# A change to a kernel

A Trainium2 kernel in raw Bass. Each change is traced through the code before it is run; then its result is given, and at the end why.

## The inputs

From the reference program:

~~~python
D_MODEL = 1024
BATCH = 1
SEQ = 512
DEPTH = 2
DEC_BATCH = 8
DEC_SEQ = 8
PAST_LEN = 2048
PAGE_SIZE = 128
N_HEADS = D_MODEL // 64
QK_NOPE = 64
QK_ROPE = 32
V_HEAD = 64
KV_LORA = D_MODEL // 4
Q_LORA = 3 * D_MODEL // 4
LATENT = KV_LORA + QK_ROPE
ROPE_THETA = 10000.0
ATTN_SCALE = (QK_NOPE + QK_ROPE) ** -0.5
Q_BLOCK = 128
D_POOL = D_MODEL
POOL_WINDOWS = (2, 4, 8, 16)
N_POOL_GROUPS = 4
POOL_GW = D_POOL // N_POOL_GROUPS
POOL_CTX = 15
D_FF = ((8 * D_MODEL // 3 + 127) // 128) * 128
CONV_W = 3
N_IN = Q_LORA + KV_LORA + QK_ROPE + D_POOL + 2 * D_MODEL
EPS = 1e-6
kernel_name = 'hybrid_pool_mla_convffn_decoder_step'
_drawn_inputs = setup_inputs
def setup_inputs(seed: int = 0) -> dict:
    key = jax.random.key(seed)
    ks = iter(list(jax.random.split(key, 32)))
    def nrm(shape, scale=1.0):
        return jax.random.normal(next(ks), shape, jnp.float32) * scale
    def gain(shape):
        return 1.0 + nrm(shape, 0.01)
    n_pages = PAST_LEN // PAGE_SIZE
    n_used = DEC_BATCH * n_pages
    n_phys = n_used + n_used // 4
    return {
        'x_prompt': nrm((BATCH, SEQ, D_MODEL)),
        'x_sample': nrm((DEC_BATCH, DEC_SEQ, D_MODEL)),
        'cache_latent': nrm((DEPTH, n_phys, PAGE_SIZE, LATENT)),
        'state_pool': nrm((DEPTH, DEC_BATCH, POOL_CTX, D_POOL)),
        'state_conv': nrm((DEPTH, DEC_BATCH, CONV_W - 1, 2 * D_FF)),
        'page_table': jax.random.permutation(next(ks), n_phys)[:n_used].reshape(DEC_BATCH, n_pages).astype(jnp.int32),
        'c_prompt': nrm((BATCH, D_MODEL)),
        'c_sample': nrm((DEC_BATCH, D_MODEL)),
        'w_ada': nrm((DEPTH, D_MODEL, 6 * D_MODEL), 0.5 * D_MODEL ** -0.5),
        'b_ada': nrm((DEPTH, 6 * D_MODEL), 0.01),
        'g_attn': gain((DEPTH, D_MODEL)),
        'w_in': nrm((DEPTH, D_MODEL, N_IN), D_MODEL ** -0.5),
        'g_q': gain((DEPTH, Q_LORA)),
        'w_uq': nrm((DEPTH, Q_LORA, N_HEADS * (QK_NOPE + QK_ROPE)), Q_LORA ** -0.5),
        'g_kv': gain((DEPTH, KV_LORA)),
        'w_uk': nrm((DEPTH, KV_LORA, N_HEADS, QK_NOPE), KV_LORA ** -0.5),
        'w_uv': nrm((DEPTH, KV_LORA, N_HEADS, V_HEAD), KV_LORA ** -0.5),
        'w_pool': nrm((DEPTH, N_POOL_GROUPS, POOL_GW, POOL_GW), POOL_GW ** -0.5),
        'pool_scale': gain((DEPTH, D_POOL)),
        'w_out': nrm((DEPTH, D_MODEL, D_MODEL), D_MODEL ** -0.5),
        'g_ffn': gain((DEPTH, D_MODEL)),
        'w_up': nrm((DEPTH, D_MODEL, 2 * D_FF), D_MODEL ** -0.5),
        'w_conv': nrm((DEPTH, CONV_W, 2 * D_FF), CONV_W ** -0.5),
        'b_conv': nrm((DEPTH, 2 * D_FF), 0.01),
        'w_down': nrm((DEPTH, D_FF, D_MODEL), D_FF ** -0.5),
        'g_final': gain((D_MODEL,)),
    }
def setup_inputs(seed=0):
    import zlib
    import numpy as np
    out = dict(_drawn_inputs(seed))
    spreads = {}
    factors = {'cache_latent': 4.098,
     'b_ada': 3.213,
     'g_attn': 5.98,
     'g_q': 27.622,
     'g_kv': 27.04,
     'pool_scale': 24.2,
     'g_ffn': 19.848,
     'b_conv': 22.733,
     'g_final': 30.28}
    for name, (base, spread) in spreads.items():
        noise = np.random.default_rng([zlib.crc32(name.encode()), seed]).standard_normal(out[name].shape)
        drawn = base * np.exp(spread * noise) if base else spread * noise
        out[name] = jnp.asarray(drawn.astype(out[name].dtype))
    for name, factor in factors.items():
        out[name] = (out[name] * factor).astype(out[name].dtype)
    return out
~~~

## The kernel

This version passes the check below. Parts that the changes do not touch are left out, as marked.

~~~python
import numpy as np
import concourse.bass as bass
from concourse import mybir
F32 = mybir.dt.float32
F32R = mybir.dt.float32r
I32 = mybir.dt.int32
ALU = mybir.AluOpType
ACT = mybir.ActivationFunctionType
AX = mybir.AxisListType
D = 1024
DEPTH = 2
TP, NB, NS = 512, 8, 8
TS = NB * NS
T = TP + TS
# ... lines 15 to 17 left out
NH, DN, DR, DV = 16, 64, 32, 64
KVL, QL = 256, 768
LAT = KVL + DR
SCALE = float((DN + DR) ** -0.5)
WINDOWS = (2, 4, 8, 16)
CTX = 15
DF = 2816
EPS = 1e-6
KD, KQ, KF = D // 128, QL // 128, DF // 128
# ... lines 27 to 31 left out
NC = 1 + NB
U_CQ, U_KV, U_KR, U_U = 0, 6, 8, 10
U_QN, U_QR, U_POOL, U_GB, U_UK, U_UV, U_OUT, U_UP, U_DOWN, UNITS = 18, 26, 30, 42, 50, 52, 54, 62, 106, 130
ADA = 6 * KD
C_KR, C_U, C_G = QL + KVL, QL + KVL + DR, QL + KVL + DR + D
P_GA, P_GF, P_PS, P_BA, P_GQ, P_GK, P_ALL = 0, 8, 16, 24, 72, 78, 80
class Signal:
    def __init__(self, sem, per_layer, ahead=0):
        self.sem, self.per_layer, self.ahead = sem, per_layer, ahead
    def at(self, l, k):
        return l * self.per_layer + (k + self.ahead)
def build(nc, A, O):
    base = 16512
# ... lines 45 to 51 left out
    raw = keep("raw", [128, 2, 1024])
# ... lines 53 to 60 left out
    par = keep("par", [128, P_ALL])
    convp = keep("convp", [128, 2, 2 * 2 * KF])
    conv_prev = keep("conv_prev", [128, 2 * NB, 2 * KF])
    mod = keep("mod", [128, 6 * KD, NC])
    gain1 = keep("gain1", [128, KD, NC])
    gain2 = keep("gain2", [128, KD, NC])
    cond = keep("cond", [128, KD, 32])
# ... lines 68 to 72 left out
    sumsq = keep("sumsq", [128, T])
    rinv = keep("rinv", [128, T])
    tmp = keep("tmp", [128, 2, T])
# ... lines 76 to 82 stand in the diff
    a = arena + 2 * KD * B
# ... lines 84 to 90 left out
    y0_at = a
# ... lines 92 to 100 left out
    q_at = a
# ... lines 102 to 104 left out
    end_at = a
    rope = at("rope", [128, 2, T], a)
    a += 2 * B
# ... lines 108 to 119 stand in the diff
    pool_rows = at("pool_rows", [128, 2, 2, 512], q_at + 8 * 135 * 4 + 64)
    lat_rows = at("lat_rows", [128, 5, LAT], q_at + 12608)
# ... lines 122 to 139 left out
    olatT = at("olatT", [128, KC, NH, NB, NS], q_at + 8192)
    olat = at("olat", [128, KVL], q_at + 16384)
# ... lines 142 to 148 stand in the diff
    a += 2 * KF * B
# ... lines 150 to 163 left out
    PS = nc.alloc_psum_tensor("PS", [128, 8, 512], F32)
    def signal(name, per_layer=0, ahead=0):
        return Signal(nc.alloc_semaphore(name), per_layer, ahead)
# ... lines 167 to 173 left out
    unit_used = signal("unit_used", UNITS, 2)
    N_TILE = dict(qkv=10, u=8, uq=12, pool=8, g=16, uk=8, uv=4, out=8, up=44, down=8)
    full = {k: signal(f"full_{k}", N_TILE[k]) for k in ("pool", "uk", "uv")}
    free = {k: signal(f"free_{k}", n, 2) for k, n in N_TILE.items()}
# ... lines 178 to 181 left out
    y_out = [signal("y_out0"), signal("y_out1")]
# ... lines 183 to 190 stand in the diff
    ssum, ssum_p, root = signal("ssum", 4), signal("ssum_p", 4), signal("root", 4)
    scaled, affine, h_tile = signal("scaled", 2 * KD), signal("affine", 2 * KD), signal("h_tile", 2 * KD, 4)
# ... lines 193 to 210 left out
    z_in, zconv, silud, prod = signal("z_in", 44), signal("zconv", 44, 2), signal("silud", KF), signal("prod", KF)
# ... lines 212 to 221 stand in the diff
        @block.sync
        def _(sp):
            sp.dma_start(rows_in[:, 0:4, :], A["x_prompt"][0].rearrange("(n p) d -> p n d", p=128)).then_inc(x_in.sem, 16)
            sp.dma_start(rows_in[0:TS, 4, :], A["x_sample"].rearrange("b s d -> (b s) d")).then_inc(x_in.sem, 16)
            for dst, src in ((ident, "ident"), (ones, "ones"), (causal, "causal"), (causal_s, "causal_s")):
                sp.dma_start(dst[:], A[src]).then_inc(const_in.sem, 16)
            sp.dma_start(ramp[:].rearrange("p a b -> p (a b)"), A["ramp"]).then_inc(const_in.sem, 16)
# ... lines 229 to 232 left out
            def unit(l, u, slot, dst, src):
                sp.wait_ge(lo_ready.sem, lo_ready.at(l, u - 1))
                sp.dma_start(dst, src).then_inc(loaded[slot].sem, 16)
            def square(l, w, u0, n, col0):
                with sp.Fori(0, n // 2) as i:
                    for s in range(2):
                        unit(l, u0 + 2 * i + s, s, raw[:, s].rearrange("p (k n) -> p k n", k=8),
                             w[bass.ds(l, 1), :, bass.ds(col0 + 256 * i + 128 * s, 128)]
# ... lines 241 to 253 stand in the diff
                wc = A["w_conv"][bass.ds(l, 1)].rearrange("a c (n p) -> (a c n) p", p=128)
                sp.dma_start(rows[0:88, 1, :], wc[0:88]).then_inc(par_in.sem, 16)
                sp.dma_start(rows[0:44, 2, :], wc[88:132]).then_inc(par_in.sem, 16)
                sp.dma_start(rows[44:88, 2, :], A["b_conv"][bass.ds(l, 1)].rearrange("a (n p) -> (a n) p", p=128)).then_inc(par_in.sem, 16)
# ... lines 258 to 260 left out
                spl = A["state_pool"][bass.ds(l, 1)].rearrange("a b r (n p) -> (a b r n) p", p=128)
# ... lines 262 to 276 stand in the diff
                        dst = raw[:, s, 0:768].rearrange("p (k h n) -> p k h n", k=KQ, h=2)
# ... lines 278 to 281 left out
                with sp.Fori(0, 2) as i:
                    for s in range(2):
                        dst = raw[:, s, 0:768].rearrange("p (k h n) -> p k h n", k=KQ, h=4)
# ... lines 285 to 321 left out
                sp.dma_start(wuv[:], A["w_uv"][bass.ds(l, 1)].rearrange("a (k p) h n -> p (a k) (h n)", p=128)).then_inc(wuv_in.sem, 16)
# ... lines 323 to 326 left out
                with sp.Fori(0, KF) as j:
# ... lines 328 to 340 stand in the diff
                pieces = loads_before(u + 4) - loads_before(u + 2) if not isinstance(i, int) else 0
                act.wait_ge(loaded[slot].sem, 16 * (l * LOADS + loads_before(u + 2) + pieces * i))
                act.wait_ge(unit_used.sem, unit_used.at(l, u + 2 * i - 1))
                nc.scalar.activation(whi[:, slot], raw[:, slot], ACT.Copy).then_inc(hi_ready.sem, 1)
            for phase in ("qkv", "u", "uq", "g", "uk", "uv", "up"):
                act.sem_inc(free[phase].sem, 2)
            act.sem_inc(ada_ev.sem, 2)
# ... lines 348 to 361 left out
            def norm_squares(l):
                with act.Fori(0, KD // 2) as i:
                    for s in range(2):
                        act.wait_ge(sq_used.sem, sq_used.at(l, 2 * i + s - 1))
                        nc.scalar.activation(tmp[:, s, :], x[:, bass.ds(2 * i + s, 1), :].rearrange("p a b -> p (a b)"), ACT.Square).then_inc(sq.sem, 1)
# ... lines 367 to 369 left out
            def norm_affine(l, k, gain, shift):
                with act.Fori(0, KD // 4) as i:
                    for s in range(4):
                        act.wait_ge(scaled.sem, scaled.at(l, KD * k + 4 * i + s + 1))
                        nc.scalar.activation(xn[:, s, 0:TP], xn[:, s, 0:TP], ACT.Identity,
                                             bias=mod[:, bass.ds(shift + 4 * i + s, 1), 0:1].rearrange("p a b -> p (a b)"),
# ... lines 376 to 378 left out
            def tiles(l, u0, n, evac):
                def pair(i):
                    for s in range(2):
                        act.wait_ge(unit_used.sem, unit_used.at(l, 2 * i + (u0 + s + 1)))
                        hi(l, u0 + s + 2 + (2 * i if isinstance(i, int) else 0), 0 if isinstance(i, int) else i, s)
                        evac(2 * i + s, s)
                if n > 2:
                    with act.Fori(0, n // 2 - 1) as i:
                        pair(i)
                pair(n // 2 - 1)
# ... lines 389 to 428 stand in the diff
                    nc.scalar.activation(ue[:, CTX:CTX + HT], PS[:, b, 0:HT], ACT.Copy)
# ... lines 430 to 439 stand in the diff
                    nc.scalar.activation(lat_rows[0:m, n, :], PS[0:m, 4 + n % 2, 0:LAT], ACT.Copy).then_inc(lat_ev.sem, 1)
# ... lines 441 to 480 left out
                for c in range(KC):
                    for g in range(2):
                        for h8 in range(8):
                            last = nc.scalar.activation(qlat[:, c, :, 2 * h8 + g, :], PS[:, 4 + 2 * c + g, 64 * h8:64 * h8 + 64].rearrange("p (b s) -> p b s", b=NB), ACT.Copy)
                last.then_inc(qlat_ev.sem, 1)
                def prompt_head(i, j):
                    h = 4 * i + j
                    for qb in range(4):
                        act.wait_ge(smax.sem, smax.at(l, 4 * h + qb + 1))
                        o = 64 * qb * (qb + 1)
                        nc.scalar.activation(prob[:, o:o + 128 * (qb + 1)], PS[:, qb, 0:128 * (qb + 1)], ACT.Exp,
                                             bias=softm[:, 4 + qb:5 + qb], scale=SCALE, accum_out=softm[:, 8 + qb:9 + qb]).then_inc(expd.sem, 1)
# ... lines 493 to 597 left out
                for n in range(11):
                    act.wait_ge(cl_T.sem, cl_T.at(l, n + 1))
                    nc.scalar.activation(conv_rows[:, 512 * n:512 * n + 512], PS[0:2 * NC, 4 + n % 4, :], ACT.Copy).then_inc(cl_ev.sem, 1)
# ... lines 601 to 612 stand in the diff
                act.wait_ge(fin_T.sem, n + 1)
# ... lines 614 to 617 left out
                dst = O["y_p"][0, 128 * n:128 * n + 128, :] if n < 4 else O["y_s"].rearrange("b s d -> (b s) d")
                act.dma_start(dst, y_rows[0:m, n % 2, :]).then_inc(y_out[n % 2].sem, 16)
# ... lines 620 to 624 left out
        def _(pool):
# ... lines 626 to 630 left out
            def norm_rests(l, k):
                for f in range(KD):
                    pool.wait_ge(affine.sem, affine.at(l, KD * k + f + 1))
                    nc.gpsimd.tensor_tensor(h_lo[:, f, :], xn[:, f % 4, :], h_hi[:, f, :].bitcast(F32), ALU.subtract).then_inc(h_tile.sem, 1)
            def head_parts(p, s, j):
                pool.sem_inc(passed[4], 1)
                nc.gpsimd.tensor_copy(q96[DN:96, s, :], qr[32 * j:32 * j + 32, bass.ds(p[0], 1), 0:TP].rearrange("p a b -> p (a b)"))
# ... lines 638 to 644 stand in the diff
                with pool.Fori(1, U_OUT // 2) as i:
# ... lines 646 to 650 left out
                pool.wait_ge(free["uv"].sem, free["uv"].at(l, 4))
# ... lines 652 to 673 left out
        def _(dve):
# ... lines 675 to 679 left out
            def over_tokens(ap):
                return ap.unsqueeze(2).broadcast_to([128, NB, NS])
            v.memset(eps[:], EPS).then_inc(eps_set.sem, 1)
            v.memset(cond[:], 0.0).then_inc(cond_zero.sem, 1)
            for g in (sq_used, gated, zconv, free["pool"], free["out"], free["down"]):
                dve.sem_inc(g.sem, 2)
            dve.sem_inc(mod_ev.sem, 2)
            for readout in (o_done, kt_d, spt_d, act_ready, x_new):
                dve.sem_inc(readout.sem, 1)
            def add_squares(l, k, f, s):
                if not (isinstance(f, int) and f == 0):
                    v.drain()
                dve.wait_ge(sq.sem, sq.at(l, f + (KD * k + 1)))
                if isinstance(f, int) and f == 0:
                    v.tensor_copy(sumsq[:], tmp[:, s, :]).then_inc(sq_used.sem, 1)
                else:
                    v.tensor_tensor(sumsq[:], sumsq[:], tmp[:, s, :], ALU.add).then_inc(sq_used.sem, 1)
            def sum_squares(l):
                add_squares(l, 0, 0, 0)
                add_squares(l, 0, 1, 1)
                with dve.Fori(1, KD // 2) as i:
                    add_squares(l, 0, 2 * i, 0)
                    add_squares(l, 0, 2 * i + 1, 1)
                v.drain().then_inc(ssum.sem, 1)
            def inverse_rms(l, sums):
                dve.wait_ge(root.sem, root.at(l, sums + 1))
                v.reciprocal(rinv[:], rinv[:])
                v.drain()
# ... lines 708 to 718 left out
            def residual(l, phase, gate, u0, units, m, s):
                dve.wait_ge(unit_used.sem, unit_used.at(l, u0 + units * (m + 1)))
                xm = flat(x[:, bass.ds(m, 1), :])
                g = mod[:, bass.ds(m + gate, 1), :].rearrange("p a b -> p (a b)")
                gated_s = rinv[:, TS * s:TS * s + TS]
                t = by_seq(gated_s)
                v.scalar_tensor_tensor(xm[:, 0:HT], PS[:, 2 * s, 0:HT], g[:, 0:1], xm[:, 0:HT], ALU.mult, ALU.add)
                v.scalar_tensor_tensor(xm[:, HT:TP], PS[:, 2 * s + 1, 0:TP - HT], g[:, 0:1], xm[:, HT:TP], ALU.mult, ALU.add)
                v.tensor_tensor(t, by_seq(PS[:, 2 * s + 1, TP - HT:HT]), over_tokens(g[:, 1:NC]), ALU.mult).then_inc(free[phase].sem, 1)
# ... lines 728 to 749 stand in the diff
                v.memset(uext[:, :, 0:CTX], 0.0)
# ... lines 751 to 753 left out
                def latent_squares(src, n, dst, s0):
                    for f in range(n):
                        dve.wait_ge(free["qkv"].sem, free["qkv"].at(l, s0 + f + 1))
                        if f == 0:
                            v.tensor_tensor(dst, src[:, f, :], src[:, f, :], ALU.mult)
                        else:
                            v.tensor_tensor(tmp[:, 0, :], src[:, f, :], src[:, f, :], ALU.mult)
                            v.drain()
                            v.tensor_tensor(dst, dst, tmp[:, 0, :], ALU.add)
# ... lines 763 to 768 stand in the diff
                dve.sem_inc(passed[2], 1)
# ... lines 770 to 772 left out
                v.tensor_tensor(tmp[0:DR, 1, :], tmp[0:DR, 1, :], rope[0:DR, 1, :], ALU.mult)
# ... lines 774 to 779 stand in the diff
                for f in range(KQ):
                    v.scalar_tensor_tensor(cq[:, f, :], cq[:, f, :], par[:, P_GQ + f:P_GQ + f + 1], rinv[:], ALU.mult, ALU.mult)
                    v.drain()
                    v.tensor_copy(cq_hi[:, f, :], cq[:, f, :])
# ... lines 784 to 789 stand in the diff
                for f in range(KC):
                    v.scalar_tensor_tensor(ckv[:, f, :], ckv[:, f, :], par[:, P_GK + f:P_GK + f + 1], kv_sum[:, 1, :], ALU.mult, ALU.mult)
                    v.drain()
                    v.tensor_copy(ckv_hi[:, f, :], ckv[:, f, :])
# ... lines 794 to 799 stand in the diff
# ... lines 800 to 802 left out
                def window_mean(g):
                    u = uext[:, 2 * g:2 * g + 2, :]
                    src, d = u, 1
                    for n in range(g + 1):
                        dst = win if (g - n) % 2 == 0 else win2[g]
                        v.tensor_tensor(dst[:, :, 2 * d - 1:], src[:, :, 2 * d - 1:], src[:, :, d - 1:UE - d], ALU.add)
                        v.drain()
                        src, d = dst, 2 * d
# ... lines 811 to 992 left out
                up_pair(KF - 1, 1)
# ... lines 994 to 1004 stand in the diff
            for f in range(KD):
                v.scalar_tensor_tensor(yT[:, f, :], x[:, f, :], g_fin[:, f:f + 1], rinv[:], ALU.mult, ALU.mult)
            v.drain().then_inc(fin_norm.sem, 1)
        @block.tensor
        def _(pe):
# ... lines 1010 to 1016 stand in the diff
            pe.wait_ge(const_in.sem, 16 * 8)
            for f in range(KD):
# ... lines 1019 to 1022 left out
                turn(PS[:, 2 * (f % 2) + 1, 0:TS], rows_in[0:TS, 4, 128 * f:128 * f + 128], TS).then_inc(start_T.sem, 1)
# ... lines 1024 to 1028 left out
            def use(l, u):
                pe.wait_ge(lo_ready.sem, lo_ready.at(l, u + 1))
            def weights(part, slot, k, m):
                return part[:, slot, m * k:m * k + m]
            def products(slot, nk, xh, xl, k0, j, first=True, last=True, m=128):
                for k in range(nk):
                    for part, operands in ((whi, (xh, xl)), (wlo, (xh,))):
                        w = weights(part, slot, k, m)
                        for o in operands:
                            for half in range(2):
                                r = mm(PS[0:m, 2 * (j % 2) + half, 0:HT], w, o[:, k0 + k, half * HT:half * HT + HT],
                                       start=(first and k == 0 and part is whi and o is xh), stop=(last and k == nk - 1 and part is wlo))
                return r
            def dense(l, phase, u0, n, nk, xh, xl, base=0, first=0):
                with pe.Fori(first // 2, n // 2) as i:
                    for s in range(2):
                        use(l, 2 * i + (u0 + s))
                        pe.wait_ge(free[phase].sem, free[phase].at(l, 2 * i + (base + s - 1)))
                        products(s, nk, xh, xl, 0, s).then_inc(unit_used.sem, 1)
            def first_two(l, u0, tile_ready, tiles_before):
                use(l, u0 + 1)
                for k in range(KD):
                    pe.wait_ge(tile_ready.sem, tile_ready.at(l, tiles_before + k + 1))
                    for s in range(2):
# ... lines 1053 to 1057 left out
                        if k == KD - 1:
                            r.then_inc(unit_used.sem, 1)
            def banks_free_of(l, phase):
                pe.wait_ge(free[phase].sem, free[phase].at(l, N_TILE[phase]))
                pe.sem_inc(passed[3], 1)
            def over_partitions(l, src, k):
                pe.wait_ge(ssum.sem, ssum.at(l, k + 1))
                for half in range(2):
# ... lines 1066 to 1092 stand in the diff
                turn(PS[:, 0, 80:168], rows[0:88, 1, :], 88)
                turn(PS[:, 0, 168:256], rows[0:88, 2, :], 88)
                for c in range(4):
# ... lines 1096 to 1127 stand in the diff
                        pe.wait_ge(lat_ev.sem, lat_ev.at(l, n - 1))
                        pe.sem_inc(passed[3], 1)
                    for c in range(KC):
                        turn(PS[0:m, 4 + n % 2, 128 * c:128 * c + 128], ckv[:, c, 128 * n:128 * n + m], 128)
                    turn(PS[0:m, 4 + n % 2, KVL:LAT], krope[:, 128 * n:128 * n + m], DR).then_inc(lat_T.sem, 1)
# ... lines 1133 to 1333 left out
                pe.wait_ge(silud.sem, silud.at(l, KF))
                for n in range(11):
                    if n >= 4:
                        pe.wait_ge(cl_ev.sem, cl_ev.at(l, n - 3))
                    for f in range(4 * n, 4 * n + 4):
                        r = turn(PS[0:2 * NC, 4 + n % 4, 128 * (f % 4):128 * (f % 4) + 128], conv_last[:, f, :], 128)
# ... lines 1340 to 1353 stand in the diff
                m = 128 if n < 4 else TS
# ... lines 1355 to 1385 left out
def kernel(**inputs):
# ... lines 1387 to 1389 left out
    arrays, A, O = {}, {}, {}
# ... lines 1391 to 1394 left out
    for name, a in arrays.items():
        A[name.removeprefix("t_")] = nc.dram_tensor(name, a.shape, mybir.dt.from_np(a.dtype), kind="ExternalInput").ap()
    for name, shape in _OUT:
        O[name] = nc.dram_tensor("o_" + name, shape, F32, kind="ExternalOutput").ap()
# ... lines 1399 to 1401 left out
~~~

## The check

Each version is built for the chip and then run in the instruction-level simulator with its race detector on. The run must end, and the outputs must be finite and agree with the reference within bounds. A version can fail by a data race, a semaphore race, a deadlock, NaN or inf, wrong values, a read of memory that it has not written, or a refusal by the build. The simulator fills memory that was never written with NaN and refuses most reads of bytes that still belong to an earlier tile. The race detector takes semaphore waits and drains, with what follows from them, as order. Queue order serves between TensorE's matmuls and transposes, except in the row-tile case below; on another engine it does not order a compute instruction's write after an earlier compute instruction's read, whatever the distance. It also counts as data races, when nothing orders them, two engines on one PSUM bank and 32-partition quadrant, reads included; two matmuls from different row tiles of one tiling mode into one bank and quadrant; and two Pool instructions in which different Q7 cores both read or both write the same 16 partitions, the cores being counted from each operand's start partition. A wait on an engine's compute instruction covers its earlier compute instructions. Most reads of SBUF or PSUM bytes last written under another tensor's name are refused, padding included.

## Change 1, to the kernel above

~~~diff
--- before.py
+++ after.py
@@ -76,7 +76,6 @@
     arena = place[0]
     def at(name, shape, off, dt=F32):
         return nc.alloc_sbuf_tensor_at(name, shape, dt, offset=off)
-    ada_w = at("ada_w", [128, 6, 1024], base + (KD * T * 4 + 31) // 32 * 32)
     B = T * 4
     h_hi = at("h_hi", [128, KD, T], arena, F32R)
     h_lo = at("h_lo", [128, KD, T], arena + KD * B, F32R)
@@ -108,12 +107,17 @@
     gate_a = at("gate_a", [128, 2, T], a)
     assert a + 2 * B <= 229376, a
     xn = at("xn", [128, 4, T], cq_at)
+    ada_first = at("ada_first", [128, 2 * KD, D], arena + 2 * KD * B)
+    ada_ring = [at(f"ada_ring{i}", [128, D], o) for i, o in enumerate((y0_at, y0_at + 4096, q_at + 18432, q_at + 22528))]
+    ada_next = at("ada_next", [128, 3, D], arena + 22528)
+    ada_rows = at("ada_rows", [128, 256], q_at + 26624)
+    next_rows = at("next_rows", [128, 256], arena + 22528 + 3 * 4096)
     y_hi = [at(f"y_hi{g}", [128, 2, T], o, F32R) for g, o in enumerate((y0_at, cq_at, cq_at + 4 * B, cq_at + 8 * B))]
     y_lo = [at(f"y_lo{g}", [128, 2, T], o + 2 * B, F32R)
             for g, o in enumerate((y0_at, cq_at, cq_at + 4 * B, cq_at + 8 * B))]
     win = at("win", [128, 2, UE], work)
     win2 = [None] + [at(f"win2_{g}", [128, 2, UE], o) for g, o in enumerate((cq_at, cq_at + 4 * B, cq_at + 8 * B), 1)]
-    kv_sum = at("kv_sum", [128, 2, T], q_at + 9 * B)
+    kv_sum = at("kv_sum", [128, 2, T], end_at + 2 * B)
     rows = at("rows", [128, 17, 128], q_at)
     pool_prev = at("pool_prev", [128, NB * CTX, KD], q_at + 17 * 512)
     pool_last = at("pool_last", [128, KD, CTX + NB * CTX], q_at)
@@ -142,7 +146,6 @@
     newk = at("newk", [NS, 2, LAT], q_at + 16384 + 1024)
     qst = at("qst", [128, 2, 3, 128], q_at + 16384 + 1024 + 2304)
     assert 16384 + 1024 + 2304 + 3072 <= 12 * B
-    ada_rows = at("ada_rows", [128, 2, 256], arena + 24576)
     a = arena + 2 * KD * B
     act_hi = at("act_hi", [128, KF, T], a, F32R)
     act_lo = at("act_lo", [128, KF, T], a + KF * B, F32R)
@@ -183,8 +186,8 @@
     PAR_LOADS = 13
     par_in, rope_in = signal("par_in", 16 * PAR_LOADS), signal("rope_in", 16)
     par_T, par_ev, prev_T, prev_ev = signal("par_T", 1), signal("par_ev", 1), signal("prev_T", 1), signal("prev_ev", 1)
-    ada_in = [signal(f"ada_in{s}", 16 * ADA // 6) for s in range(6)]
-    ada_used, ada_p = signal("ada_used", ADA, 6), signal("ada_p", 6)
+    ada_in = [signal(f"ada_in{s}", 16 if s < 16 else 16 * 8) for s in range(20)]
+    ada_used = signal("ada_used", ADA)
     ada_ev, ada_T, mod_ev = signal("ada_ev", 6, 2), signal("ada_T", 6), signal("mod_ev", 6, 2)
     cond_zero = signal("cond_zero")
     sq, sq_used = signal("sq", 2 * KD), signal("sq_used", 2 * KD, 2)
@@ -212,10 +215,14 @@
     act_hi_done, act_ready = signal("act_hi_done", KF), signal("act_ready", KF, 1)
     cl_T, cl_ev = signal("cl_T", 11), signal("cl_ev", 11, 1)
     cl_out = signal("cl_out", 32)
-    x_new = signal("x_new", 1, 1)
+    x_new, x_down = signal("x_new", 1, 1), signal("x_down", KD)
     passed = [nc.alloc_semaphore(f"passed_{e}") for e in ("sp", "act", "dve", "pe", "pool")]
     def two(ap):
         return ap.rearrange("p (a b) -> p a b", a=2)
+    def ada_slot(l, n):
+        if n < 2 * KD:
+            return (ada_first[:, n] if l == 0 else ada_next[:, n % 3]), ada_in[n], 1
+        return ada_ring[n % 4][:], ada_in[16 + n % 4], (n - 2 * KD) // 4 + 1
     def bank_pair(j):
         return PS[:, 2 * (j % 2):2 * (j % 2) + 2, 0:HT]
     with nc.Block() as block:
@@ -241,13 +248,25 @@
                              .rearrange("a (k p) n -> p (a k) n", p=128))
             sp.wait_ge(tab_in.sem, 16)
             for l in range(DEPTH):
-                def conditioning(i):
-                    for s in range(6):
-                        r, k = divmod(6 * i + s, KD)
-                        sp.wait_ge(ada_used.sem, ada_used.at(l, 6 * i + (s - 5)))
-                        sp.dma_start(ada_w[:, s], A["w_ada"][l, 128 * k:128 * k + 128, D * r:D * r + D]).then_inc(ada_in[s].sem, 16)
-                sp.wait_ge(unit_used.sem, unit_used.at(l, 0))
-                conditioning(0)
+                def conditioning(l, n):
+                    r, k = divmod(n, KD)
+                    dst, landed, _ = ada_slot(l, n)
+                    sp.dma_start(dst, A["w_ada"][l, 128 * k:128 * k + 128, D * r:D * r + D]).then_inc(landed.sem, 16)
+                def ring_load(n):
+                    if n >= 2 * KD + 4:
+                        sp.wait_ge(ada_used.sem, ada_used.at(l, n - 3))
+                    elif l == 0:
+                        sp.wait_ge(ada_used.sem, ada_used.at(l, 2 * KD))
+                    conditioning(l, n)
+                def cq_unit(u):
+                    unit(l, u, u % 2, raw[:, u % 2].rearrange("p (k n) -> p k n", k=8),
+                         A["w_in"][l, :, 128 * u:128 * u + 128].rearrange("(k p) n -> p k n", p=128))
+                if l == 0:
+                    for n in range(2 * KD):
+                        conditioning(l, n)
+                else:
+                    cq_unit(0)
+                    cq_unit(1)
                 sp.wait_ge(x_new.sem, x_new.at(l, 0))
                 for r, (name, n) in zip((P_GA, P_GF, P_PS, P_BA, P_GQ, P_GK), (("g_attn", 8), ("g_ffn", 8), ("pool_scale", 8), ("b_ada", 48), ("g_q", 6), ("g_kv", 2))):
                     sp.dma_start(rows[r:r + n, 0, :], A[name][bass.ds(l, 1)].rearrange("a (n p) -> (a n) p", p=128)).then_inc(par_in.sem, 16)
@@ -262,15 +281,23 @@
                 sp.dma_start(rows[:, 9:16, :], spl[0:896].rearrange("(c r) p -> r c p", r=128)).then_inc(par_in.sem, 16)
                 sp.dma_start(rows[0:64, 16, :], spl[896:960]).then_inc(par_in.sem, 16)
                 sp.dma_start(rope[:].rearrange("p a b -> p (a b)"), A["rope"]).then_inc(rope_in.sem, 16)
-                for i in range(1, ADA // 6):
-                    conditioning(i)
-                sp.wait_ge(ada_used.sem, ada_used.at(l, ADA - 4))
-                sp.sem_inc(passed[0], 1)
-                square(l, A["w_in"], U_CQ, 8, 0)
+                if l == 0:
+                    cq_unit(0)
+                    cq_unit(1)
+                for u in range(2, U_KR):
+                    cq_unit(u)
+                    ring_load(2 * KD + 2 * u - 4)
+                    ring_load(2 * KD + 2 * u - 3)
                 for s in range(2):
                     unit(l, U_KR + s, s, raw[:, s, 0:128].rearrange("p (k n) -> p k n", k=4),
                          A["w_in"][bass.ds(l, 1), 512 * s:512 * s + 512, C_KR:C_KR + DR].rearrange("a (k p) n -> p (a k) n", p=128))
-                square(l, A["w_in"], U_U, 8, C_U)
+                    ring_load(2 * KD + 12 + 2 * s)
+                    ring_load(2 * KD + 13 + 2 * s)
+                for f in range(KD):
+                    unit(l, U_U + f, f % 2, raw[:, f % 2].rearrange("p (k n) -> p k n", k=8),
+                         A["w_in"][l, :, C_U + 128 * f:C_U + 128 * f + 128].rearrange("(k p) n -> p k n", p=128))
+                    ring_load(2 * KD + 16 + 2 * f)
+                    ring_load(2 * KD + 17 + 2 * f)
                 w_uq = A["w_uq"].rearrange("a (k p) (h n) -> p a k h n", p=128, n=DN + DR)
                 with sp.Fori(0, 4) as i:
                     for s in range(2):
@@ -328,13 +355,18 @@
                     for s in range(2):
                         unit(l, U_UP + 2 * j + s, s, raw[:, s].rearrange("p (k n) -> p k n", k=8),
                              A["w_up"][bass.ds(l, 1), :, bass.ds(DF * s + 128 * j, 128)].rearrange("a (k p) n -> p (a k) n", p=128))
-                with sp.Fori(0, 4) as i:
-                    for v in range(6):
-                        kk = 8 if v % 3 < 2 else KF - 16
-                        r0 = 1024 * (v % 3)
-                        unit(l, U_DOWN + 6 * i + v, v % 2, raw[:, v % 2, 0:128 * kk].rearrange("p (k n) -> p k n", k=kk),
-                             A["w_down"][bass.ds(l, 1), r0:r0 + 128 * kk, bass.ds(256 * i + 128 * (v // 3), 128)]
-                             .rearrange("a (k p) n -> p (a k) n", p=128))
+                for w in range(24):
+                    c, m = w % 3, w // 3
+                    kk = 8 if c < 2 else KF - 16
+                    unit(l, U_DOWN + w, w % 2, raw[:, w % 2, 0:128 * kk].rearrange("p (k n) -> p k n", k=kk),
+                         A["w_down"][l, 1024 * c:1024 * c + 128 * kk, 128 * m:128 * m + 128].rearrange("(k p) n -> p k n", p=128))
+                    if l + 1 < DEPTH and 2 <= w < 2 + 2 * KD:
+                        n = w - 2
+                        if n < 3:
+                            sp.wait_ge(unit_used.sem, unit_used.at(l, U_DOWN))
+                        else:
+                            sp.wait_ge(ada_used.sem, ada_used.at(l + 1, n - 2))
+                        conditioning(l + 1, n)
         @block.scalar
         def _(act):
             def hi(l, u, i, slot):
@@ -389,40 +421,52 @@
             def tile_of(t, f):
                 return two(t[:, bass.ds(f, 1), :].rearrange("p a b -> p (a b)"))
             for l in range(DEPTH):
-                norm_squares(l)
+                def conditioned_rows(l, r, dst):
+                    act.wait_ge(ada_used.sem, ada_used.at(l, KD * r + KD))
+                    if r > 0 or l > 0:
+                        act.wait_ge(ada_T.sem, ada_T.at(l, r))
+                    nc.scalar.activation(dst[:], PS[:, 4 + r % 2, 0:256], ACT.Copy).then_inc(ada_ev.sem, 1)
+                if l == 0:
+                    norm_squares(0)
                 root_of(l, 0, D)
-                def conditioned_rows(r):
-                    act.wait_ge(ada_p.sem, ada_p.at(l, r + 1))
-                    act.wait_ge(ada_T.sem, ada_T.at(l, max(r - 1, 0)))
-                    nc.scalar.activation(ada_rows[:, r % 2, :], PS[:, 4 + r % 2, 0:256], ACT.Copy).then_inc(ada_ev.sem, 1)
-                conditioned_rows(0)
-                conditioned_rows(1)
+                if l == 0:
+                    conditioned_rows(l, 0, ada_rows)
+                    conditioned_rows(l, 1, ada_rows)
+                else:
+                    hi(l, 0, 0, 0)
+                    hi(l, 1, 0, 1)
                 act.wait_ge(par_T.sem, par_T.at(l, 1))
                 nc.scalar.activation(par[:], PS[:, 0, 0:P_ALL], ACT.Copy)
                 nc.scalar.activation(convp[:].rearrange("p a b -> p (a b)"), PS[:, 0, 80:256], ACT.Copy)
                 cp = conv_prev[:].rearrange("p a b -> p (a b)")
                 nc.scalar.activation(cp[:, 0:512], PS[:, 1, :], ACT.Copy)
                 nc.scalar.activation(cp[:, 512:704], PS[:, 0, 256:448], ACT.Copy).then_inc(par_ev.sem, 1)
-                for r in range(2, 6):
-                    conditioned_rows(r)
-                act.wait_ge(ada_used.sem, ada_used.at(l, ADA - 2))
-                hi(l, 0, 0, 0)
-                hi(l, 1, 0, 1)
                 act.wait_ge(prev_T.sem, prev_T.at(l, 1))
                 pp = pool_prev[:].rearrange("p a b -> p (a b)")
                 nc.scalar.activation(pp[:, 0:512], PS[:, 4, :], ACT.Copy)
                 nc.scalar.activation(pp[:, 512:960], PS[:, 5, 0:448], ACT.Copy).then_inc(prev_ev.sem, 1)
+                if l == 0:
+                    hi(l, 0, 0, 0)
+                    hi(l, 1, 0, 1)
                 norm_affine(l, 0, gain1, 0)
                 def to_cq(f, s):
                     nc.scalar.activation(tile_of(cq, f), bank_pair(s), ACT.Copy).then_inc(free["qkv"].sem, 1)
                 def to_ckv(f, s):
                     nc.scalar.activation(tile_of(ckv, f), bank_pair(s), ACT.Copy).then_inc(free["qkv"].sem, 1)
-                tiles(l, U_CQ, 6, to_cq)
-                tiles(l, U_KV, 2, to_ckv)
+                def tile(u, evac, f):
+                    act.wait_ge(unit_used.sem, unit_used.at(l, u + 1))
+                    hi(l, u + 2, 0, u % 2)
+                    evac(f, u % 2)
+                for u in range(6):
+                    tile(U_CQ + u, to_cq, u)
+                conditioned_rows(l, 2, ada_rows)
+                for u in range(2):
+                    tile(U_KV + u, to_ckv, u)
                 hi(l, U_KR + 2, 0, 0)
                 act.wait_ge(unit_used.sem, unit_used.at(l, U_KR + 2))
                 nc.scalar.activation(two(krope[:]), PS[0:DR, 0:2, 0:HT], ACT.Copy).then_inc(free["qkv"].sem, 2)
                 hi(l, U_KR + 3, 0, 1)
+                conditioned_rows(l, 3, ada_rows)
                 def to_u(f, s):
                     b = 2 * s
                     ue = uext[:, bass.ds(f, 1), :].rearrange("p a b -> p (a b)")
@@ -430,10 +474,14 @@
                     nc.scalar.activation(ue[:, CTX + HT:US], PS[:, b + 1, 0:TP - HT], ACT.Copy)
                     nc.scalar.activation(ue[:, US:UE].rearrange("p (b c) -> p b c", b=NB)[:, :, CTX:], PS[:, b + 1, TP - HT:HT].rearrange("p (b c) -> p b c", b=NB),
                                          ACT.Copy).then_inc(free["u"].sem, 1)
-                tiles(l, U_U, 4, to_u)
+                for f in range(4):
+                    tile(U_U + f, to_u, f)
+                conditioned_rows(l, 4, ada_rows)
                 root_of(l, 1, QL)
                 root_of(l, 2, KVL)
-                tiles(l, U_U + 4, 4, lambda f, s: to_u(f + 4, s))
+                for f in range(4, KD):
+                    tile(U_U + f, to_u, f)
+                conditioned_rows(l, 5, ada_rows)
                 for n in range(5):
                     act.wait_ge(lat_T.sem, lat_T.at(l, n + 1))
                     m = 128 if n < 4 else TS
@@ -601,12 +649,19 @@
                 act.wait_ge(cl_ev.sem, cl_ev.at(l, 11))
                 act.dma_start(O["conv_p"][bass.ds(l, 1)].rearrange("a b r d -> (a b r) d"), conv_rows[0:2, :]).then_inc(cl_out.sem, 16)
                 act.dma_start(O["conv_s"][bass.ds(l, 1)].rearrange("a b r d -> (a b r) d"), conv_rows[2:2 * NC, :]).then_inc(cl_out.sem, 16)
-                with act.Fori(0, 11) as i:
-                    hi(l, U_DOWN + 2, i, 0)
-                    hi(l, U_DOWN + 3, i, 1)
+                def down_squares(m):
+                    act.wait_ge(x_down.sem, x_down.at(l, m + 1))
+                    act.wait_ge(sq_used.sem, sq_used.at(l + 1, m - 1))
+                    nc.scalar.activation(tmp[:, m % 2, :], x[:, m, :], ACT.Square).then_inc(sq.sem, 1)
+                for w in range(22):
+                    hi(l, U_DOWN + 2 + w, 0, w % 2)
+                    if l + 1 < DEPTH and w in (10, 18):
+                        conditioned_rows(l + 1, w // 10 - (w == 10), next_rows)
+                    if w >= 3 and w % 3 == 0:
+                        down_squares(w // 3 - 1)
+                down_squares(KD - 1)
                 act.wait_ge(cl_out.sem, cl_out.at(l, 32))
                 act.sem_inc(passed[1], 1)
-            norm_squares(DEPTH)
             root_of(DEPTH, 0, D)
             for n in range(5):
                 m = 128 if n < 4 else TS
@@ -638,7 +693,6 @@
                 nc.gpsimd.drain()
                 nc.gpsimd.tensor_copy(k96[0:DN, s, :], kn[64 * s:64 * s + 64, bass.ds(p[1], 1), :].rearrange("p a b -> p (a b)")).then_inc(k_asm.sem, 1)
             for l in range(DEPTH):
-                pool.wait_ge(ada_used.sem, ada_used.at(l, ADA))
                 lo(l, 0, 0)
                 lo(l, 1, 1)
                 norm_rests(l, 0)
@@ -728,22 +782,28 @@
                 v.drain()
                 v.tensor_tensor(xm[:, TP:T], xm[:, TP:T], gated_s, ALU.add)
             for l in range(DEPTH):
-                sum_squares(l)
-                inverse_rms(l, 0)
-                dve.wait_ge(par_ev.sem, par_ev.at(l, 1))
-                def modulation(r):
+                if l == 0:
+                    sum_squares(0)
+                def modulation(l, r, biased=True):
                     dve.wait_ge(ada_T.sem, ada_T.at(l, r + 1))
                     vector = mod[:, KD * r:KD * r + KD, :].rearrange("p (j c) n -> p j c n", c=2)
                     bias = par[:, P_BA + KD * r:P_BA + KD * r + KD].rearrange("p (j c) -> p j c", c=2)
                     for c in range(2):
-                        turned = PS[:, 6 + r % 2, 128 * c:128 * c + 128].rearrange("p (j n) -> p j n", j=4)
-                        last = v.tensor_tensor(vector[:, :, c, :], turned[:, :, 0:NC], bias[:, :, c].unsqueeze(2).broadcast_to([128, 4, NC]), ALU.add)
+                        turned = PS[:, 4 + r % 2, 256 + 128 * c:384 + 128 * c].rearrange("p (j n) -> p j n", j=4)
+                        if biased:
+                            last = v.tensor_tensor(vector[:, :, c, :], turned[:, :, 0:NC], bias[:, :, c].unsqueeze(2).broadcast_to([128, 4, NC]), ALU.add)
+                        else:
+                            last = v.tensor_copy(vector[:, :, c, :], turned[:, :, 0:NC])
                     last.then_inc(mod_ev.sem, 1)
-                for r in range(6):
-                    modulation(r)
+                inverse_rms(l, 0)
+                if l == 0:
+                    modulation(l, 0, biased=False)
+                    modulation(l, 1, biased=False)
+                    v.drain()
+                dve.wait_ge(par_ev.sem, par_ev.at(l, 1))
+                v.tensor_tensor(mod[:, 0:16, :], mod[:, 0:16, :], par[:, P_BA:P_BA + 16].unsqueeze(2).broadcast_to([128, 16, NC]), ALU.add)
                 v.drain()
                 v.scalar_tensor_tensor(gain1[:], mod[:, 8:16, :], 1.0, par[:, P_GA:P_GF].unsqueeze(2).broadcast_to([128, KD, NC]), ALU.add, ALU.mult)
-                v.scalar_tensor_tensor(gain2[:], mod[:, 32:40, :], 1.0, par[:, P_GF:P_PS].unsqueeze(2).broadcast_to([128, KD, NC]), ALU.add, ALU.mult)
                 v.drain()
                 normalise(l, 0, gain1, 0)
                 dve.wait_ge(prev_ev.sem, prev_ev.at(l, 1))
@@ -763,6 +823,7 @@
                         v.drain()
                     v.drain().then_inc(ssum.sem, 1)
                 latent_squares(cq, KQ, sumsq[:], 0)
+                modulation(l, 2)
                 latent_squares(ckv, KC, kv_sum[:, 0, :], KQ)
                 dve.wait_ge(free["qkv"].sem, free["qkv"].at(l, 10))
                 dve.wait_ge(rope_in.sem, rope_in.at(l, 16))
@@ -774,6 +835,7 @@
                 v.tensor_tensor(krope[:], krope[:], rope[0:DR, 0, :], ALU.mult)
                 v.drain()
                 v.tensor_tensor(krope[:], krope[:], tmp[0:DR, 1, :], ALU.add)
+                modulation(l, 3)
                 dve.wait_ge(root.sem, root.at(l, 2))
                 v.reciprocal(rinv[:], rinv[:])
                 v.drain()
@@ -784,6 +846,9 @@
                     v.drain()
                     v.tensor_tensor(cq_lo[:, f, :], cq[:, f, :], cq_hi[:, f, :].bitcast(F32), ALU.subtract)
                 v.drain().then_inc(cqn.sem, 1)
+                modulation(l, 4)
+                v.drain()
+                v.scalar_tensor_tensor(gain2[:], mod[:, 32:40, :], 1.0, par[:, P_GF:P_PS].unsqueeze(2).broadcast_to([128, KD, NC]), ALU.add, ALU.mult)
                 dve.wait_ge(root.sem, root.at(l, 3))
                 v.reciprocal(kv_sum[:, 1, :], kv_sum[:, 1, :])
                 v.drain()
@@ -794,6 +859,7 @@
                     v.drain()
                     v.tensor_tensor(ckv_lo[:, f, :], ckv[:, f, :], ckv_hi[:, f, :].bitcast(F32), ALU.subtract)
                 v.drain().then_inc(ckvn.sem, 1)
+                modulation(l, 5)
                 dve.wait_ge(free["u"].sem, free["u"].at(l, KD))
                 v.tensor_copy(pool_last[:, :, 0:CTX], uext[:, :, US - CTX:US])
                 for b in range(NB):
@@ -994,11 +1060,16 @@
                 gate_value(KF - 1, 1)
                 act_rest(KF - 1, 1)
                 v.drain()
-                with dve.Fori(0, KD // 2) as i:
-                    residual(l, "down", 40, U_DOWN, 3, 2 * i, 0)
-                    residual(l, "down", 40, U_DOWN, 3, 2 * i + 1, 1)
+                for m in range(KD):
+                    residual(l, "down", 40, U_DOWN, 3, m, m % 2)
+                    v.drain().then_inc(x_down.sem, 1)
+                    if m > 0:
+                        add_squares(l + 1, 0, m - 1, (m - 1) % 2)
+                    if l + 1 < DEPTH and m in (3, 6):
+                        modulation(l + 1, m // 3 - 1, biased=False)
                 v.drain().then_inc(x_new.sem, 1)
-            sum_squares(DEPTH)
+                add_squares(l + 1, 0, KD - 1, 1)
+                v.drain().then_inc(ssum.sem, 1)
             dve.wait_ge(root.sem, root.at(DEPTH, 1))
             v.reciprocal(rinv[:], rinv[:])
             v.drain()
@@ -1010,7 +1081,6 @@
             mm = nc.tensor.matmul
             pe.sem_inc(unit_used.sem, 2)
             pe.sem_inc(spv.sem, 2)
-            pe.sem_inc(ada_used.sem, 6)
             def turn(out, src, k):
                 return nc.tensor.transpose(out, src, ident[0:k, 0:k])
             pe.wait_ge(x_in.sem, 32)
@@ -1066,27 +1136,29 @@
                     r = mm(PS[:, (0 if k == 0 else 6) + half, 0:HT], ones[:], src[:, half * HT:half * HT + HT], start=True, stop=True)
                 r.then_inc(ssum_p.sem, 1)
             for l in range(DEPTH):
-                def ada_round(r):
-                    pe.wait_ge(ada_ev.sem, ada_ev.at(l, r - 1))
-                    for k in range(KD):
-                        n = KD * r + k
-                        pe.wait_ge(ada_in[n % 6].sem, ada_in[n % 6].at(l, 16 * (n // 6 + 1)))
-                        for j in range(4):
-                            o = mm(PS[32 * j:32 * j + 32, 4 + r % 2, 0:256], cond[:, k, :], ada_w[:, n % 6, 256 * j:256 * j + 256],
-                                   start=k == 0, stop=k == KD - 1)
-                        o.then_inc(ada_used.sem, 1)
-                    nc.tensor.drain().then_inc(ada_p.sem, 1)
-                def ada_turn(r):
+                def ada_step(l, n):
+                    r, k = divmod(n, KD)
+                    src, landed, count = ada_slot(l, n)
+                    if k == 0:
+                        pe.wait_ge(ada_ev.sem, ada_ev.at(l, r - 1))
+                    pe.wait_ge(landed.sem, landed.at(l, 16 * count))
+                    for j in range(4):
+                        o = mm(PS[32 * j:32 * j + 32, 4 + r % 2, 0:256], cond[:, k, :], src[:, 256 * j:256 * j + 256],
+                               start=k == 0, stop=k == KD - 1)
+                    o.then_inc(ada_used.sem, 1)
+                def ada_turn(l, r, src):
                     pe.wait_ge(ada_ev.sem, ada_ev.at(l, r + 1))
                     pe.wait_ge(mod_ev.sem, mod_ev.at(l, r - 1))
                     for c in range(2):
-                        o = turn(PS[:, 6 + r % 2, 128 * c:128 * c + 128], ada_rows[:, r % 2, 128 * c:128 * c + 128], 128)
+                        o = turn(PS[:, 4 + r % 2, 256 + 128 * c:384 + 128 * c], src[:, 128 * c:128 * c + 128], 128)
                     o.then_inc(ada_T.sem, 1)
-                pe.wait_ge(cl_ev.sem, cl_ev.at(l, 0))
-                ada_round(0)
-                pe.wait_ge(x_new.sem, x_new.at(l, 0))
                 over_partitions(l, sumsq, 0)
-                ada_round(1)
+                if l == 0:
+                    for n in range(12):
+                        ada_step(l, n)
+                    ada_turn(l, 0, ada_rows)
+                    for n in range(12, 2 * KD):
+                        ada_step(l, n)
                 pe.wait_ge(root.sem, root.at(l, 1))
                 pe.wait_ge(par_in.sem, par_in.at(l, 16 * PAR_LOADS))
                 turn(PS[:, 0, 0:80], rows[0:80, 0, :], 80)
@@ -1096,32 +1168,49 @@
                     turn(PS[:, 1, 128 * c:128 * c + 128], rows[:, 3 + c, :], 128)
                 turn(PS[:, 0, 256:384], rows[:, 7, :], 128)
                 turn(PS[:, 0, 384:448], rows[0:64, 8, :], 64).then_inc(par_T.sem, 1)
-                ada_turn(0)
-                for r in range(2, 6):
-                    ada_round(r)
-                    ada_turn(r - 1)
-                ada_turn(5)
-                pe.wait_ge(mod_ev.sem, mod_ev.at(l, 5))
+                if l == 0:
+                    ada_turn(l, 1, ada_rows)
+                pe.wait_ge(mod_ev.sem, mod_ev.at(l, 2))
                 pe.sem_inc(passed[3], 1)
                 for c in range(7):
                     turn(PS[:, 4 + c // 4, 128 * (c % 4):128 * (c % 4) + 128], rows[:, 9 + c, :], 128)
                 turn(PS[:, 5, 384:448], rows[0:64, 16, :], 64).then_inc(prev_T.sem, 1)
                 pe.wait_ge(par_ev.sem, par_ev.at(l, 1))
-                pe.wait_ge(mod_ev.sem, mod_ev.at(l, 6))
+                def ada_pair(i):
+                    ada_step(l, 2 * KD + 2 * i)
+                    ada_step(l, 2 * KD + 2 * i + 1)
                 first_two(l, U_CQ, h_tile, 0)
-                dense(l, "qkv", U_CQ, 8, KD, h_hi, h_lo, first=2)
+                pe.wait_ge(prev_ev.sem, prev_ev.at(l, 1))
+                for u in range(2, 8):
+                    use(l, U_CQ + u)
+                    pe.wait_ge(free["qkv"].sem, free["qkv"].at(l, u - 1))
+                    products(u % 2, KD, h_hi, h_lo, 0, u % 2).then_inc(unit_used.sem, 1)
+                    if u == 7:
+                        ada_turn(l, 2, ada_rows)
+                    ada_pair(u - 2)
                 pe.wait_ge(free["qkv"].sem, free["qkv"].at(l, 7))
                 for s in range(2):
                     use(l, U_KR + s)
                     products(s, 4, h_hi, h_lo, 4 * s, 0, first=s == 0, last=s == 1, m=DR).then_inc(unit_used.sem, 1)
+                    ada_pair(6 + s)
                 banks_free_of(l, "qkv")
-                dense(l, "u", U_U, 4, KD, h_hi, h_lo)
-                over_partitions(l, sumsq, 1)
-                pe.wait_ge(root.sem, root.at(l, 2))
-                over_partitions(l, kv_sum[:, 0, :], 2)
-                dense(l, "u", U_U + 4, 4, KD, h_hi, h_lo, 4)
+                for f in range(KD):
+                    use(l, U_U + f)
+                    pe.wait_ge(free["u"].sem, free["u"].at(l, f - 1))
+                    products(f % 2, KD, h_hi, h_lo, 0, f % 2).then_inc(unit_used.sem, 1)
+                    if f == 1:
+                        ada_turn(l, 3, ada_rows)
+                    if f == 5:
+                        ada_turn(l, 4, ada_rows)
+                    ada_pair(8 + f)
+                    if f == 3:
+                        over_partitions(l, sumsq, 1)
+                        pe.wait_ge(root.sem, root.at(l, 2))
+                        over_partitions(l, kv_sum[:, 0, :], 2)
+                ada_turn(l, 5, ada_rows)
                 pe.wait_ge(root.sem, root.at(l, 3))
                 pe.wait_ge(ckvn.sem, ckvn.at(l, 1))
+                pe.wait_ge(mod_ev.sem, mod_ev.at(l, 6))
                 for n in range(5):
                     m = 128 if n < 4 else TS
                     if n >= 2:
@@ -1340,14 +1429,19 @@
                     r.then_inc(cl_T.sem, 1)
                 pe.wait_ge(act_ready.sem, act_ready.at(l, KF))
                 banks_free_of(l, "up")
-                with pe.Fori(0, 4) as i:
-                    for t in range(2):
-                        pe.wait_ge(free["down"].sem, free["down"].at(l, 2 * i + (t - 1)))
-                        for c in range(3):
-                            w = 3 * t + c
-                            use(l, 6 * i + (U_DOWN + w))
-                            products(w % 2, min(8, KF - 8 * c), act_hi, act_lo, 8 * c, t, first=c == 0, last=c == 2).then_inc(unit_used.sem, 1)
-            pe.wait_ge(x_new.sem, x_new.at(DEPTH, 0))
+                pe.wait_ge(cl_ev.sem, cl_ev.at(l, 11))
+                pe.sem_inc(passed[3], 1)
+                for m in range(KD):
+                    pe.wait_ge(free["down"].sem, free["down"].at(l, m - 1))
+                    for c in range(3):
+                        w = 3 * m + c
+                        use(l, U_DOWN + w)
+                        products(w % 2, min(8, KF - 8 * c), act_hi, act_lo, 8 * c, m % 2, first=c == 0, last=c == 2).then_inc(unit_used.sem, 1)
+                        if l + 1 < DEPTH:
+                            if 2 <= w < 2 + 2 * KD:
+                                ada_step(l + 1, w - 2)
+                            if w in (11, 19):
+                                ada_turn(l + 1, w // 19, next_rows)
             over_partitions(DEPTH, sumsq, 0)
             pe.wait_ge(fin_norm.sem, 1)
             for n in range(5):
~~~

### Trace

**1. Hunks.**
- a. `ada_w` is removed.
- b. `ada_first`, `ada_ring`, `ada_next`, `ada_rows` and `next_rows` are added; `kv_sum` moves to `end_at + 2*B`.
- c. The old `ada_rows` is removed.
- d. `ada_in` becomes 20 signals, `ada_used` loses its lead of 6, `ada_p` goes.
- e. `x_down` and `ada_slot` are added.
- f–h. SP: conditioning loads are interleaved with weight units; next-layer loads move into the down loop.
- i–k. ACT: `conditioned_rows` is spread out; `down_squares` is added.
- l. Pool: the `ada_used` wait is removed.
- - m–r. DVE: `modulation` reads banks 4/5, columns 256:512; `gain2` moves later; square sums move into the down loop.
- - s–v. PE: `ada_step` and `ada_turn` are interleaved; the `cl_ev`, `x_new` and `mod_ev` waits change.

**2. Layout.** B = 576·4 = 2304.
- `ada_first` spans 65536 bytes from arena+16B = arena+36864.
- `ada_next` spans arena+22528..34816 and `next_rows` 34816..35840. Both lie inside `h_lo` (18432..36864).
- The q region is 12B = 27648 by the printed assert. Ring slots 2 and 3 cover q_at+18432..26624, and `ada_rows` covers 26624..27648, an exact fit.
- `pool_prev` covers q_at+8704..12544, `lat_rows` 12608..18368 and `rows` 0..8704, all below the ring.
- `kv_sum` at end_at+2B is the address of `gate_a`, inside the asserted bound.
- The offsets of `y0_at`, `q_at` and `cq_at` are left out, so what `ada_first` covers cannot be summed.

**3. Does `ada_first` overlap other early loads?** In layer 0, SP issues 16 loads into `ada_first`. It waits `x_new.at(0,0)` = 1, which is pre-set, then loads `rows` at `q_at` and `rope` at `end_at`. An overlap would be an unordered pair. The deciding offsets are left out.

**4. Semaphore count.** `ada_in` grows by 14, `x_down` adds one and `ada_p` removes one, a net of +14. The Trainium skill ("Trainium Kernel Development and Optimization") gives 256 semaphores per core. The total cannot be formed from the printed lines.

**5. Ring counts.** Loads n = 16..47 give 8 per slot, matching `16*8` per layer.
- n=16 waits `ada_used` ≥ 16 in layer 0, freeing `ada_first`.
- n=20 waits 17, the reader of n=16 in the same slot.
- n=47 waits 44, the reader of n=43.
- In layer 1, n=16..19 have no `ada_used` wait. They follow `cq_unit(2)`, which needs `lo_ready.at(1,1)`, and the `x_new.at(1,0)` wait. That wait follows the last residual, hence every layer-0 matmul, so the old contents are free.

**6. Next-layer slots.** n=0..2 wait `unit_used.at(l,U_DOWN)` = 108, all up matmuls done, so the PE readers of `h_lo` are finished. n=3 waits `ada_used.at(1,1)` = 49, the step that read slot 0.

Deadlock? Load n is issued after unit w=n+2. That unit needs `lo` of w−2, which needs unit w−4 used. PE runs step n after products w. Load 3, issued after unit 5, needs step 0, which follows products 2. No cycle forms.

**7. Layer-0 start.** PE `over_partitions` waits `ssum`, then runs steps 0..7 in bank 4 (`ada_ev.at(0,-1)` = 1, pre-set) and 8..11 in bank 5.
- `ada_turn(0)` waits `ada_ev` 3, ACT's read of bank 4. DVE then reads bank 4 while PE writes bank 5.
- `conditioned_rows(0,1)` waits `ada_used` 16 and `ada_T` 1, so turn 0 has read `ada_rows` before the overwrite.
- `mod_ev.at(0,2)` = 4 covers both modulations before the `prev_T` turns into banks 4/5.
- `par` is read only after `par_ev`, the bias being added separately.

**8. Accumulation flags.** Each row group uses `start=k==0` per quadrant. A turn clears bits in its own bank, so it must miss an open group there.
- Turn 2 (bank 4) is issued at u=7, after steps 16..25. Row 2 closed at step 23 and row 3 is open in bank 5.
- Turn 3 (bank 5) comes at f=1, after steps 32,33 in bank 4.
- Turn 4 comes at f=5, after steps 40,41 in bank 5.
- In the down loop, turn 0 at w=11 follows step 9 and turn 1 at w=19 follows step 15.

Every turn lands in a bank whose group is closed.

**9. Row r+2 against DVE's read of row r.** Step k=0 of row r waits only `ada_ev.at(l,r-1)`, ACT's read of row r−2. DVE's `modulation(l,r-2)` reads the same bank at columns 256:512. The Trainium skill ("PSUM — Partial Sum Buffer") states that different addresses in one bank and quadrant still collide. The old turns used banks 6/7, so this pair is new.
- Rows 2 and 3: `mod_ev.at(l,2)` and `prev_ev` precede them.
- Row 4 starts at step 32, f=0, `ada_pair(8)`, writing bank 4. It must follow `modulation(l,2)`.

PE waits before step 32:
- `ada_ev.at(l,3)` = 5, which is `conditioned_rows(2)`, an ACT instruction earlier than turn 2.
- `banks_free_of("qkv")`, `free["qkv"]` 10, incremented by ACT.
- `ada_in` for n=32, whose SP side waits `ada_used`.
- `lo_ready` from Pool, which depends on `hi_ready` from ACT.

`ada_turn(l,3)` waits `mod_ev.at(l,2)` = 4, which covers only modulations 0 and 1, and it comes after step 32 in any case. ACT up to f=0 last depends on DVE through `scaled` in `norm_affine`, earlier than `modulation(2)`. The DVE read sits after `latent_squares(cq)` and a wait on `ada_T` 3. No printed wait orders it before step 32. The first order arrives with `ssum` at f=3 (`latent_squares(ckv)` follows `modulation(2)`), after steps 32..39 have been issued. PE writes to bank 4 and DVE reads of bank 4 are unordered.

**10. Row 5.** Step 40 at f=4 writes bank 5 against `modulation(3)`. PE has waited `ssum.at(l,3)`, from `latent_squares(ckv)`, which precedes `modulation(3)` on DVE. `root` comes from ACT via `ssum_p`. `mod_ev.at(l,3)` at f=5 covers only modulation 2. This is a second unordered pair on bank 5. ACT's `conditioned_rows(4)` reading bank 4 is likewise not ordered with `modulation(2)` by its own waits (`ada_used` 40, `ada_T` 4).

**11. Down squares.** ACT calls `down_squares` at w = 3,6,…,21, giving m = 0..6, then m=7, eight in all. `down_squares(0)` needs residual 0, hence units w=0..2, whose `hi` calls were issued earlier. `conditioned_rows(l+1,0)` at w=10 needs step 7, which follows products 9, with `hi` at loop w=7. The index `w//10-(w==10)` gives 0 at w=10 and 1 at w=18. DVE `modulation(l+1,0)` at m=3 needs the turn at w=11. `free["down"]` for m=5 follows residual 3, which does not block it. The counts agree and no cycle appears.

**12. Removed waits.**
- Pool's `ada_used` wait guarded `ada_w` overlaying the weight buffers, which is gone.
- PE's `x_new` wait is replaced by `ssum`, which follows the last residual.
- `cl_ev.at(l,11)` now precedes the down-loop use of banks 4/5.

**13. Weighing.** No printed wait orders `modulation(l,2)` on DVE with `ada_step` 32 on bank 4, or `modulation(l,3)` with step 40 on bank 5. The check counts two engines on one bank and quadrant as a data race. Timing may usually put the DVE read earlier, but the detector judges by waits. Possible earlier faults (the semaphore count, the `ada_first` overlap) rest on lines left out. The forecast is a data race in layer 0 on PSUM bank 4.

Verdict before the run: it fails with a data race (chance of passing: 10 in 100).

### Result

The version failed with a data race.

~~~text
PsumBankConflict: PSUM bank conflict (core 0): PE WRITE(PS) and the earlier DVE READ(PS) both use PSUM bank 4, partitions 0-31, and nothing orders them: the earlier instruction is DVE instruction #63 and engine PE is only synchronized with DVE instructions through #41.
Prior Instruction I-7186 : DVE TensorTensor out=[dt.float32@mod_62_set+153:[[432, 128], [18, 4], [1, 9]]] in=[dt.float32@PS_set+2432:[[4096, 128], [32, 4], [1, 9]], dt.float32@par_59_set+41:[[80, 128], [2, 4], [0, 9]]] op=AluOpType.add  update:S[mod_ev]++1
Current Instruction I-11109 :  PE Matmult wait:S[ada_in16]>=80 out=[dt.float32@PS_set+2048:[[4096, 32], [1, 256]]] in=[dt.float32@ada_ring0_89_set:[[1024, 128], [1, 256]], dt.float32@cond_65_set:[[256, 128], [1, 32]]] start_tensor_calc=True stop_tensor_calc=False tile_size=(128, 32) tile_position=(0, 0) 
~~~

## Trying a fix

Steps 9 and 10 found this. `mod+153` and `PS+2432` are the second half of `modulation(0, 2)`; `ada_in16>=80` with `ada_ring0` is `ada_step` 32, writing `PS+2048`. Rows 4 and 5 both need a `mod_ev` wait before their first step.

~~~diff
--- before.py
+++ after.py
@@ -1141,4 +1141,5 @@
                     src, landed, count = ada_slot(l, n)
                     if k == 0:
+                        pe.wait_ge(mod_ev.sem, mod_ev.at(l, r - 1))
                         pe.wait_ge(ada_ev.sem, ada_ev.at(l, r - 1))
                     pe.wait_ge(landed.sem, landed.at(l, 16 * count))
~~~

With the lead of 2, `mod_ev.at(l, r - 1)` counts modulations 0 to r-2, so both banks are covered, and ACT's next read follows through `ada_used`. Step 32 waits for modulation 2, whose turn is issued at u=7; step 40 waits for modulation 3, turned at f=1: no cycle. The early rows wait on counts already owed. The main risk is a second fault in left-out lines or the new overlays. Chance of passing: 72 in 100.

The patched version passed the check.

The patched version passed the check; it was not run on a chip. The patch cures the fault: each row's first step waits for the modulation that read its bank. PE gives up issuing step 32, and the products behind it, before `modulation(l, 2)` ends; step 40 likewise with `modulation(l, 3)`. The equal wait in `ada_turn` becomes redundant. No run tested row 5 alone, and the printed lines show no further place to mend.

## Why change 1 failed

The rule is in the Trainium skill, "PSUM — Partial Sum Buffer": two engines on one bank and quadrant collide even at disjoint columns. In the passing kernel DVE read the turned rows in banks 6/7, so ACT was the reader of the row banks 4/5 and `ada_ev` sufficed. A chip is exposed too: if the accesses overlap in time, that page gives a collision error and wrong reads (not run).

The trace in hindsight. Step 9 decided it and holds. The message supports its walk of waits, PE being synchronized with DVE only through #41 while the read is #63.

Step 10's further pairs, step 40 against `modulation(3)` and `conditioned_rows(4)` against `modulation(2)`, were not reported by a run. The patched version orders both, the second through `ada_used`.

The message comes from the run, so the build had accepted the semaphores, which settles step 4. The patched version leaves `ada_first` where it was and passes, so the overlap feared in step 3 is no fault. Its pass also agrees with the absence of a deadlock in steps 6 and 11. Step 9's Pool chain and step 12's account of what Pool's `ada_used` wait guarded rested on left-out lines.

To carry over. When a PSUM result is moved into spare columns of a bank that matmuls reuse, list every engine that now reads that bank and check that the next access to it by another engine, a matmul or a read, is ordered after each of those reads, by a wait on the reader's semaphore or through other waits that follow it; disjoint columns in one bank and quadrant give no protection.
